# A change to a kernel

A Trainium2 kernel in raw Bass. Each change is traced through the code before it is run; then its result is given, and at the end why.

## The inputs

From the reference program:

~~~python
D_MODEL = 1024
BATCH = 1
SEQ = 256
DEPTH = 2
N_MIXERS = 2
N_CONV_LAYERS = (DEPTH + 1) // 2
N_MLA_LAYERS = DEPTH // 2
NORM_EPS = 1e-6
CONV_WIDTH = 31
MLA_HEADS = 16
QK_NOPE_DIM = 64
QK_ROPE_DIM = 32
V_HEAD_DIM = 64
Q_LORA_RANK = 384
KV_LORA_RANK = 256
ROPE_THETA = 10000.0
Q_BLOCK = 128
N_MEM = 256
XA_HEADS = 4
XA_HEAD_DIM = D_MODEL // XA_HEADS
N_GROUPS = 4
EXPERTS_PER_GROUP = 8
N_EXPERTS = N_GROUPS * EXPERTS_PER_GROUP
TOP_K_IN_GROUP = 2
EXPERT_FF = 256
kernel_name = "hybrid_conformer_mla_memxattn_hmoe"
_drawn_inputs = setup_inputs
def setup_inputs(seed: int = 0) -> dict:
    key = jax.random.key(seed)
    ks = iter(jax.random.split(key, 64))
    f32 = jnp.float32
    def w(shape, fan_in):
        return jax.random.normal(next(ks), shape, f32) * (fan_in ** -0.5)
    def gain(shape):
        return 1.0 + 0.01 * jax.random.normal(next(ks), shape, f32)
    def bias(shape, scale=0.01):
        return scale * jax.random.normal(next(ks), shape, f32)
    D = D_MODEL
    NC, NM, L = N_CONV_LAYERS, N_MLA_LAYERS, DEPTH
    x = jax.random.normal(next(ks), (BATCH, SEQ, D), f32)
    mem = jax.random.normal(next(ks), (BATCH, N_MEM, D), f32)
    offs = jax.random.randint(next(ks), (BATCH, 1), 0, 1024, dtype=jnp.int32)
    positions = (offs + jnp.arange(SEQ, dtype=jnp.int32)[None, :]).astype(jnp.int32)
    return {
        "x": x, "mem": mem, "positions": positions,
        "norm_mix": gain((L, D)),
        "conv_w_in": w((NC, D, 2 * D), D), "conv_b_in": bias((NC, 2 * D)),
        "conv_w_dw": w((NC, CONV_WIDTH, D), CONV_WIDTH), "conv_b_dw": bias((NC, D)),
        "conv_ln_g": gain((NC, D)), "conv_ln_b": bias((NC, D)),
        "conv_w_out": w((NC, D, D), D), "conv_b_out": bias((NC, D)),
        "mla_w_down": w((NM, D, Q_LORA_RANK + KV_LORA_RANK + QK_ROPE_DIM), D),
        "mla_q_norm": gain((NM, Q_LORA_RANK)),
        "mla_w_uq": w((NM, Q_LORA_RANK, MLA_HEADS * (QK_NOPE_DIM + QK_ROPE_DIM)), Q_LORA_RANK),
        "mla_kv_norm": gain((NM, KV_LORA_RANK)),
        "mla_w_ukv": w((NM, KV_LORA_RANK, MLA_HEADS * (QK_NOPE_DIM + V_HEAD_DIM)), KV_LORA_RANK),
        "mla_w_o": w((NM, MLA_HEADS * V_HEAD_DIM, D), MLA_HEADS * V_HEAD_DIM),
        "norm_xa": gain((L, D)), "norm_mem": gain((L, D)),
        "xa_wq": w((L, D, D), D), "xa_wkv": w((L, D, 2 * D), D), "xa_wo": w((L, D, D), D),
        "norm_ffn": gain((L, D)),
        "moe_w_grp": w((L, D, N_GROUPS), D), "moe_b_grp": bias((L, N_GROUPS)),
        "moe_w_exp": w((L, D, N_EXPERTS), D), "moe_b_exp": bias((L, N_EXPERTS)),
        "moe_w_gate": w((L, N_EXPERTS, D, EXPERT_FF), D),
        "moe_w_up": w((L, N_EXPERTS, D, EXPERT_FF), D),
        "moe_w_down": w((L, N_EXPERTS, EXPERT_FF, D), EXPERT_FF),
        "final_norm": gain((D,)),
    }
def setup_inputs(seed=0):
    import zlib
    import numpy as np
    out = dict(_drawn_inputs(seed))
    spreads = {}
    factors = {'norm_mix': 2.834,
     'conv_ln_b': 2.694,
     'mla_q_norm': 7.643,
     'mla_kv_norm': 5.954,
     'norm_xa': 6.237,
     'norm_mem': 5.718,
     'moe_b_grp': 3.142,
     'moe_b_exp': 3.007,
     'final_norm': 5.798}
    for name, (base, spread) in spreads.items():
        noise = np.random.default_rng([zlib.crc32(name.encode()), seed]).standard_normal(out[name].shape)
        drawn = base * np.exp(spread * noise) if base else spread * noise
        out[name] = __import__('jax').numpy.asarray(drawn.astype(out[name].dtype))
    for name, factor in factors.items():
        out[name] = (out[name] * factor).astype(out[name].dtype)
    return out
~~~

## The kernel

This version passes the check below. Parts that the changes do not touch are left out, as marked.

~~~python
from contextlib import ExitStack
import numpy as np
import concourse.bass as bass
from concourse import mybir
F32 = mybir.dt.float32
I32 = mybir.dt.int32
ALU = mybir.AluOpType
ACT = mybir.ActivationFunctionType
AX = mybir.AxisListType
P = 128
EPS = 1e-6
NEG = -1e30
# ... lines 13 to 22 left out
    def add(self, name, owner):
        self.n += 1
        self.count["filled"] += 1
        self.count[owner] += 1
        self.at[name] = {"n": self.n - 1, "owner": owner, "filled": self.count["filled"], "freed": self.count[owner]}
        self.order[self.n - 1] = name
# ... lines 29 to 109 left out
def trunk(nc, A, out):
    _, T, D = A["x"].shape
    TT = T // P
    KD = D // P
    W = A["conv_w_dw"].shape[1]
    NMEM = A["mem"].shape[1]
    QR = A["mla_q_norm"].shape[1]
    KVR = A["mla_kv_norm"].shape[1]
    ROPE = A["mla_w_down"].shape[2] - QR - KVR
    DOWN = QR + KVR + ROPE
    NOPE = VD = 64
    QKD = NOPE + ROPE
    H = A["mla_w_uq"].shape[2] // QKD
# ... lines 123 to 128 left out
    FF = A["moe_w_gate"].shape[3]
    HALF = 512
# ... lines 131 to 138 left out
    U_CIN = 0
# ... lines 140 to 161 left out
    tiles = Tiles()
    alt = ("dve", "act")
    tiles.add("prm", "dve")
    for j in range(4):
        tiles.add(f"n0_{j}", alt[j % 2])
    tiles.add("glu_0", "dve")
    for j in range(4):
        tiles.add(f"mem_{j}", alt[j % 2])
# ... lines 170 to 189 left out
    for l in range(2):
        if l == 1:
            for j in range(4):
                tiles.add(f"n4_{j}", alt[j % 2])
            for t in range(TT):
                tiles.add(f"dnA_{t}", "act")
                tiles.add(f"dnB_{t}", "act")
            for j in range(3):
                tiles.add(f"cT_{j}", alt[j % 2])
# ... lines 199 to 209 stand in the diff
                tiles.add(f"ms_{hd}", "dve")
            for hd in range(H):
                if hd + AHEAD < H:
                    tiles.add(f"ms_{hd + AHEAD}", "dve")
# ... lines 214 to 219 left out
        for j in range(4):
            tiles.add(f"nx{l}_{j}", alt[j % 2])
        for j in range(4):
            tiles.add(f"xq{l}_{j}", alt[j % 2])
# ... lines 224 to 235 left out
        for j in range(4):
            tiles.add(f"nf{l}_{j}", alt[j % 2])
# ... lines 238 to 241 left out
        before_moe.append(dict(tiles.count, mid=0, ga_dve=0, ga_act=0))
# ... lines 243 to 245 left out
    with ctx:
        def sb(name, shape, dt=F32):
            return ctx.enter_context(nc.sbuf_tensor(name, shape, dt))
        def sem(name):
            return ctx.enter_context(nc.semaphore(name))
        banks = [ctx.enter_context(nc.psum_tensor(f"bank{i}", [P, 512], F32)) for i in range(NBANK)]
        ring = sb("ring", [P, RING * UNIT])
        h = sb("h", [P, TT, D])
        xhat = sb("xhat", [P, TT, D])
# ... lines 255 to 261 stand in the diff
        ones = sb("ones", [P, P])
        mean_of = sb("mean_of", [P, P])
        slot_no = sb("slot_no", [P, SLOTS])
        slot_no_i = sb("slot_no_i", [P, SLOTS], I32)
        desc = sb("desc", [P, EG])
        causal = sb("causal", [P, 3 * P])
        router = sb("router", [P, 2, KD, G + E])
        router_b = sb("router_b", [P, 2, G + E])
# ... lines 270 to 276 stand in the diff
        most = sb("most", [P, 2], I32)
        gain_of = prmT[:, 0:KD * NA_ROWS].rearrange("p (k r) -> p k r", k=KD)
        conv_of = prmT[:, KD * NA_ROWS:].rearrange("p (k r) -> p k r", k=KD)
        R_MIX, R_XA, R_MEM, R_FFN = 0, 2, 4, 6
        R_BDW, R_LNG, R_LNB, R_BA, R_BG, R_QN, R_KVN = range(W, W + 7)
        prm_a = kv1[0:NA_ROWS, 0:D]
        prm_b = kv1[0:NB_ROWS, D:2 * D]
        def view(t, at, *shape):
            n = int(np.prod(shape))
            v = t[:, at:at + n]
            if len(shape) == 2:
                return v.rearrange("p (a b) -> p a b", a=shape[0])
            if len(shape) == 3:
                return v.rearrange("p (a b c) -> p a b c", a=shape[0], b=shape[1])
            return v
        xkT = [view(kv0, 0, KD, NMEM), view(kv1, 0, KD, NMEM)]
        xv = [view(kv0, 2048, 2, D), view(kv1, 2048, 2, D)]
        PADDED = W - 1 + T
        u_pad = view(scratch, 0, KD, PADDED)
        conv = view(scratch, 2304, KD, T)
        mem_rows = view(scratch, 4352, 2, D)
        conv_sq = view(scratch, 4352, KD, T)
        memT = [xhat[:, :, :].rearrange("p a b -> p (a b)").rearrange("p (k m) -> p k m", k=KD), view(scratch, 6400, KD, NMEM)]
        sig = view(scratch, 8448, 2, T)
        ln_rstd = view(scratch, 8960, T)
        ln_sum = view(scratch, 9216, T)
        pooled_tap = view(scratch, 9472, T)
        POOLED = 1
        xqT = view(scratch, 0, KD, T)
# ... lines 306 to 319 stand in the diff
        prob = view(scratch, DEPTH * 3 * P, DEPTH, 3 * P)
        probT = view(scratch, 7168, 2, 3 * P)
        xg = scratch[:, 0:KD * EG * SLOTS].rearrange("p (k e c) -> p k e c", k=KD, e=EG)
        pick = view(scratch, 2048, TT, EG * SLOTS)
        yslot = view(scratch, 2560, QUADS, D)
        put = view(scratch, 4608, QUADS, TT, P)
        hmid = view(scratch, 5120, QUADS, FF)
        gated = view(scratch, 5632, QUADS, FF)
        hmidT = view(scratch, 6144, FF // P, P)
        bank_filled, dve_freed, act_freed = sem("bank_filled"), sem("dve_freed"), sem("act_freed")
        unit_landed = [sem(f"unit_landed{i}") for i in range(RING)]
        rows_cleared, mem_landed, pos_landed, prm_landed, small_landed, row_landed = (
            sem("rows_cleared"),
            sem("mem_landed"), sem("pos_landed"), sem("prm_landed"), sem("small_landed"), sem("row_landed"))
        x_landed = [sem(f"x_landed{t}") for t in range(TT)]
        pool_step, consts_ready, bias_added = sem("pool_step"), sem("consts_ready"), sem("bias_added")
        rms_ready, normed = sem("rms_ready"), sem("normed")
        dve_step, act_step = sem("dve_step"), sem("act_step")
# ... lines 338 to 342 left out
        down_ready, roped, ktok_ready = sem("down_ready"), sem("roped"), sem("ktok_ready")
# ... lines 344 to 372 left out
        def wait_filled(eng, name):
            eng.wait_ge(bank_filled, tiles.at[name]["filled"])
            return banks[tiles.at[name]["n"] % NBANK]
# ... lines 376 to 380 left out
        def open_bank(pe, name):
            n = tiles.at[name]["n"]
            if n >= NBANK:
                wait_evac(pe, tiles.order[n - NBANK])
            return banks[n % NBANK]
# ... lines 386 to 444 left out
        def _(sp):
# ... lines 446 to 452 left out
            def load(i, src, *shape):
                slot_free(i)
                sp.dma_start(unit(i, *shape), src).then_inc(unit_landed[i % RING], 16)
            def by_channel(i, w, cols):
                load(i, w.rearrange("(p k) n -> p k n", k=KD)[:, :, cols:cols + 256], KD, 256)
            def k_by_p(i, w, f):
                for q in range(2):
                    src = w.rearrange("(k p) n -> p k n", p=P)[:, 4 * q:4 * q + 4, f * HALF:(f + 1) * HALF]
                    load(i + q, src, 4, HALF)
            def p_by_k(i, w, c0, n):
                for q in range(2):
                    src = w.rearrange("(p k) n -> p k n", k=KD)[:, 4 * q:4 * q + 4, c0:c0 + n]
                    load(i + q, src, 4, n)
            for t in range(TT):
# ... lines 467 to 473 stand in the diff
                            (prm_b[R_BDW:R_BDW + 1, :], A["conv_b_dw"]),
                            (prm_b[R_LNG:R_LNG + 1, :], A["conv_ln_g"]),
                            (prm_b[R_LNB:R_LNB + 1, :], A["conv_ln_b"]),
                            (prm_b[R_BA:R_BG + 1, :], A["conv_b_in"][0].rearrange("(r n) -> r n", r=2)),
# ... lines 478 to 483 stand in the diff
                if j == 1:
                    sp.dma_start(bcast_row[:, :], A["conv_b_out"].partition_broadcast(P)).then_inc(row_landed, 16)
                    sp.dma_start(pos_i[:, :], A["positions"][0].rearrange("(t p) -> p t", p=P),
                                 allow_slow_non_contiguous=True).then_inc(pos_landed, 16)
# ... lines 488 to 495 left out
            def keys(l):
                for j in range(4):
                    if l == 0 or j >= LATE_KEYS:
                        by_channel(U_XK[l][j], A["xa_wkv"][l], 256 * j)
# ... lines 500 to 507 left out
            def cross(l):
                if l == 0:
                    values(1, 0)
                for j in range(4):
                    by_channel(U_XQ[l] + j, A["xa_wq"][l], 256 * j)
# ... lines 513 to 516 left out
            def load_expert(s, what, group, slot):
                kind, quad, which, half = what
                if kind == "down":
                    ex = group * EG + (quad * QUAD + which)
                    src, dst = A["moe_w_down"][s.l, ex].rearrange("(k p) n -> p k n", p=P), unit(slot, FF // P, D)
                else:
                    ex = group * EG + (quad * QUAD + 2 * which)
                    src = A[f"moe_w_{kind}"][s.l, bass.ds(ex, 2)].rearrange("e (p k) n -> p e k n", k=KD)
                    src = src[:, :, half * KD // 2:(half + 1) * KD // 2, :]
                    dst = unit(slot, UNIT).rearrange("p (e k n) -> p e k n", e=2, k=KD // 2)
                sp.dma_start(dst, src).then_inc(s.landed[slot % RING], 16)
            def sweep(s, repeat=None):
# ... lines 529 to 532 left out
                for i, what in enumerate(FIRST_UNITS + late + TURN_UNITS[:RING]):
                    if what[0] == "key":
                        by_channel(U_XK[1][what[1]], A["xa_wkv"][1], 256 * what[1])
# ... lines 536 to 582 left out
            for t in range(TT):
                sp.wait_ge(normed, 14 + t + 1)
                sp.dma_start(out[0, t * P:(t + 1) * P, :], xhat[:, t, :]).then_inc(stored, 16)
            sp.wait_ge(stored, 16 * TT)
        @block.gpsimd
        def _(pool):
            n = 0
            def step(ins):
                nonlocal n
                n += 1
                ins.then_inc(pool_step, 1)
                pool.wait_ge(pool_step, n)
            nc.gpsimd.memset(prm_b[32:NB_ROWS, :], 0.0).then_inc(rows_cleared, 1)
            pool.wait_ge(rows_cleared, 1)
            nc.gpsimd.memset(ident[:, :], 0.0).then_inc(consts_ready, 1)
            pool.wait_ge(consts_ready, 1)
            nc.gpsimd.affine_select(out=ident[:, :], in_=ident[:, :], compare_op=ALU.not_equal, fill=1.0,
                                    base=0, pattern=[[-1, P]], channel_multiplier=1).then_inc(consts_ready, 1)
            pool.wait_ge(consts_ready, 2)
            nc.gpsimd.memset(stat[:, 63:64], EPS).then_inc(consts_ready, 1)
            pool.wait_ge(consts_ready, 3)
            step(nc.gpsimd.memset(ones[:, :], 1.0))
            step(nc.gpsimd.affine_select(out=before[:, :], in_=ones[:, :], compare_op=ALU.is_gt, fill=0.0,
# ... lines 606 to 612 left out
            for c in (0, 2):
                step(nc.gpsimd.affine_select(out=causal[:, c * P:(c + 1) * P], in_=causal[:, c * P:(c + 1) * P],
                                             compare_op=ALU.is_ge, fill=NEG, base=0, pattern=[[-1, P]],
                                             channel_multiplier=1))
# ... lines 617 to 623 stand in the diff
                if tap == 0:
                    step(nc.gpsimd.tensor_scalar(conv[:, POOLED, :], taps, w, conv_of[:, POOLED, R_BDW:R_BDW + 1], ALU.mult, ALU.add))
                else:
                    step(nc.gpsimd.tensor_scalar(pooled_tap, taps, w, None, ALU.mult))
# ... lines 628 to 636 left out
            for hd in range(H):
# ... lines 638 to 640 left out
                nc.gpsimd.tensor_scalar(pr[:, 0:P], pr[:, 0:P], stat[:, c:c + 1], None, ALU.mult).then_inc(m_part_ready, 1)
                pool.wait_ge(m_part_ready, hd + 1)
                nc.gpsimd.tensor_scalar(pr[:, P:3 * P], pr[:, P:3 * P], stat[:, c + 1:c + 2], None,
                                        ALU.mult).then_inc(m_prob_ready, 1)
        @block.scalar
        def _(act):
            def copy(dst, src):
                return nc.scalar.activation(dst, src, ACT.Copy)
            for dst, src in ((prm_a[R_MIX:R_MIX + 2, :], A["norm_mix"]), (prm_a[R_XA:R_XA + 2, :], A["norm_xa"]),
                             (prm_a[R_MEM:R_MEM + 2, :], A["norm_mem"]), (prm_a[R_FFN:R_FFN + 2, :], A["norm_ffn"])):
                act.dma_start(dst, src).then_inc(prm_landed, 16)
            act.wait_ge(rows_cleared, 1)
            act.dma_start(prm_b[0:W, :], A["conv_w_dw"][0]).then_inc(prm_landed, 16)
            n_steps = 0
            def root_mean_square(src, c, n, junk):
                nonlocal n_steps
                n_steps += 1
                nc.scalar.activation(junk, src, ACT.Square, accum_out=c).then_inc(act_step, 1)
                act.wait_ge(act_step, n_steps)
                return nc.scalar.activation(c, c, ACT.Sqrt, bias=stat[:, 63:64], scale=1.0 / n)
            def load_table(function):
                nonlocal n_steps
                n_steps += 1
                nc.scalar.activation(stat[:, 62:63], stat[:, 63:64], function).then_inc(act_step, 1)
                act.wait_ge(act_step, n_steps)
            def rms(i, src, t, junk):
                root_mean_square(src, stat[:, 2 * i + t + 1:2 * i + t + 2], D, junk).then_inc(rms_ready, 1)
            def gained(name, row):
                for j in (1, 3):
                    b = wait_filled(act, f"{name}_{j}")
                    for q in range(2):
                        k = 2 * j + q
                        ins = nc.scalar.activation(hT[:, k, :], b[:, q * T:(q + 1) * T], ACT.Copy,
# ... lines 674 to 679 stand in the diff
            wait_evac(act, "prm")
            gained("n0", R_MIX)
            act.wait_ge(mem_landed, 16)
            for t in range(TT):
# ... lines 684 to 701 left out
            def keys(l, j):
                b = wait_filled(act, f"xk{l}_{j}")
                evac(copy(xkT[l][:, 2 * j:2 * j + 2, :], b[:, :].rearrange("p (a b) -> p a b", a=2)), f"xk{l}_{j}")
            def values(l, f, t):
                b = wait_filled(act, f"xv{l}_{f}_{t}")
                evac(copy(xv[l][:, t, f * HALF:(f + 1) * HALF], b[:, :]), f"xv{l}_{f}_{t}")
# ... lines 708 to 721 left out
            evac(nc.scalar.activation(ln_rstd, b[:, 0:T], ACT.Sqrt, bias=stat[:, 63:64]), "var")
            for j in range(KD):
                act.wait_ge(ln_scaled, j // 4 + 1)
                nc.scalar.activation(hT[:, j, :], conv[:, j, :], ACT.Silu, bias=conv_of[:, j, R_LNB:R_LNB + 1],
                                     scale=conv_of[:, j, R_LNG:R_LNG + 1]).then_inc(swished, 1)
            keys(1, 3)
            def cross(l):
                i = 2 if l == 0 else 5
                prev = "cout" if l == 0 else "mw"
                for t in range(TT):
                    wait_evac(act, f"{prev}_{NH - 1}_{t}")
                    rms(i, h[:, t, :], t, xhat[:, t, :])
# ... lines 734 to 754 left out
            def route(l):
# ... lines 756 to 763 left out
                nc.scalar.activation(rt[:, 8:16], rt[:, 0:8], ACT.Exp).then_inc(route_exp, 1)
                act.wait_ge(route_diff, 2 * l + 2)
                nc.scalar.activation(rt[:, 18:20], rt[:, 16:18], ACT.Exp).then_inc(route_exp, 1)
                if l == 0:
                    values(1, 1, 1)
            def run_part(pl):
# ... lines 770 to 803 left out
                if pl.part == "prologue" and pl.repeat is None and pl.s.late:
                    for j in range(LATE_KEYS):
                        act.wait_ge(late_filled, j + 1)
                        copy(xkT[1][:, 2 * j:2 * j + 2, :], banks[LATE_BANK + j][:, :].rearrange("p (a b) -> p a b", a=2)).then_inc(late_kept, 1)
# ... lines 808 to 812 left out
            def moe(l):
# ... lines 814 to 823 left out
                load_table(ACT.Sqrt)
# ... lines 825 to 827 left out
            for t in range(TT):
                act.wait_ge(dve_freed, Place(sweeps[0][0], "epilogue").freed(f"sc1_{NH - 1}_{t}")[0])
                rms(4, h[:, t, :], t, xhat[:, t, :])
            gained("n4", R_MIX + 1)
            for t in range(TT):
                b = wait_filled(act, f"dnA_{t}")
                evac(copy(down[:, t, 0:HALF], b[:, :]), f"dnA_{t}")
                b = wait_filled(act, f"dnB_{t}")
                evac(copy(down[:, t, HALF:DOWN], b[:, 0:DOWN - HALF]), f"dnB_{t}")
                wait_evac(act, f"dnB_{t}")
                for q, (c0, c1) in enumerate(((0, QR), (QR, QR + KVR))):
                    root_mean_square(down[:, t, c0:c1], stat[:, 52 + 2 * t + q:53 + 2 * t + q], c1 - c0,
                                     squares_junk[:, 2 * t + q, 0:c1 - c0]).then_inc(down_rms_ready, 1)
            b = wait_filled(act, "cT_1")
            nc.scalar.activation(cT[:, 2, :], b[:, 0:T], ACT.Copy, scale=conv_of[:, 2, R_QN:R_QN + 1])
            evac(nc.scalar.activation(cT[:, 3, :], b[:, T:2 * T], ACT.Copy, scale=conv_of[:, 0, R_KVN:R_KVN + 1]), "cT_1")
# ... lines 844 to 846 left out
            load_table(ACT.Exp)
            for t in range(TT):
                for n in range(3):
                    b = wait_filled(act, f"uq_{n}_{t}")
                    evac(copy(qtok[:, t, n * HALF:(n + 1) * HALF], b[:, :]), f"uq_{n}_{t}")
            def heads(name, dst):
# ... lines 853 to 864 stand in the diff
                act.wait_ge(m_max_ready, hd + 1)
                if hd >= DEPTH:
                    wait_filled(act, f"mp_{hd - DEPTH}")
                for t in range(TT):
                    c = 32 + 4 * (hd % DEPTH) + t
                    a0, a1 = SPANS[t]
                    ins = nc.scalar.activation(prob[:, hd % DEPTH, a0:a1], score[:, hd % DEPTH, a0:a1], ACT.Exp,
                                               bias=stat[:, c:c + 1], scale=MSCALE, accum_out=stat[:, c + 2:c + 3])
# ... lines 873 to 875 left out
            for hd in range(H):
                if hd + 2 < H:
# ... lines 878 to 881 left out
                evac(copy(probT[:, hd % 2, :], b[:, 0:3 * P]), f"mp_{hd}")
                if hd % 2:
                    b = wait_filled(act, f"mo_{hd // 2}")
                    evac(copy(hT[:, hd // 2, :], b[:, 0:T]), f"mo_{hd // 2}")
# ... lines 886 to 889 left out
            for t in range(TT):
                act.wait_ge(dve_freed, Place(sweeps[1][0], "epilogue").freed(f"sc1_{NH - 1}_{t}")[0])
                rms(7, h[:, t, :], t, xhat[:, t, :])
        @block.vector
        def _(dve):
# ... lines 895 to 901 left out
            def step(ins):
                dve.wait_ge(dve_step, mark(ins))
            def norm(i, src, dst):
                for t in range(TT):
                    c = stat[:, 2 * i + t + 1:2 * i + t + 2]
                    dve.wait_ge(rms_ready, 2 * i + t + 1)
                    step(v.reciprocal(c, c))
                    v.tensor_scalar(dst[:, t, :], src[:, t, :], c, None, ALU.mult).then_inc(normed, 1)
            def gained(name, row):
                for j in (0, 2):
                    b = wait_filled(dve, f"{name}_{j}")
                    for q in range(2):
                        k = 2 * j + q
                        ins = v.tensor_scalar(hT[:, k, :], b[:, q * T:(q + 1) * T], gain_of[:, k, row:row + 1], None, ALU.mult)
                    evac(ins, f"{name}_{j}")
            def add_residual(name):
                for f in range(NH):
                    for t in range(TT):
# ... lines 920 to 928 stand in the diff
            dve.wait_ge(consts_ready, 4)
            done_tap = {}
            for m in range(KD // 2):
                for j in (2 * m, 2 * m + 1):
# ... lines 933 to 964 left out
            for q in range(2):
                s = conv[:, 4 * q:4 * q + 4, :]
                ins = v.tensor_tensor(s, s, b[:, 0:T].unsqueeze(1).to_broadcast([P, 4, T]), ALU.subtract)
# ... lines 968 to 974 left out
            for q in range(2):
                s = conv[:, 4 * q:4 * q + 4, :]
                v.tensor_tensor(s, s, ln_rstd.unsqueeze(1).to_broadcast([P, 4, T]), ALU.mult).then_inc(ln_scaled, 1)
            dve.wait_ge(pos_landed, 16)
            dve.wait_ge(consts_ready, 4)
            ang, full, r, rc = (rope_t[:, q, :, :] for q in range(4))
            posf = stat[:, 50:50 + TT]
# ... lines 982 to 989 left out
            src = full
            for c in (c1, c2, c3):
                step(v.scalar_tensor_tensor(out=r, in0=ang, scalar=-c, in1=src, op0=ALU.mult, op1=ALU.add))
                src = r
# ... lines 994 to 1004 left out
            def cross(l):
# ... lines 1006 to 1016 left out
                for hd in range(XH):
# ... lines 1018 to 1020 left out
                    v.tensor_tensor(xprob[:, hd, :, :], xprob[:, hd, :, :],
                                    su.unsqueeze(2).to_broadcast([P, TT, NMEM]), ALU.mult).then_inc(x_prob_ready, 1)
# ... lines 1023 to 1047 left out
            def route(l):
# ... lines 1049 to 1065 left out
                v.tensor_tensor(taken, group.unsqueeze(3).to_broadcast([P, TT, G, EG]),
                                chosen.unsqueeze(2).to_broadcast([P, TT, G, EG]), ALU.mult).then_inc(assigned, 1)
# ... lines 1068 to 1078 left out
                v.tensor_copy(rt[:, 39:40], rt[:, 38:39]).then_inc(routed, 1)
# ... lines 1080 to 1177 left out
            norm(4, h, xhat)
            gained("n4", R_MIX + 1)
            for t in range(TT):
                dve.wait_ge(down_rms_ready, 2 * (t + 1))
                c = stat[:, 52 + 2 * t:54 + 2 * t]
# ... lines 1183 to 1187 left out
            kr = down[:, :, QR + KVR:DOWN]
            HR = ROPE // 2
# ... lines 1190 to 1197 left out
            for j in (0, 2):
                b = wait_filled(dve, f"cT_{j}")
                ins = v.tensor_scalar(cT[:, 2 * j, :], b[:, 0:T], conv_of[:, 0 if j == 0 else 1, (R_QN if j == 0 else R_KVN):(R_QN if j == 0 else R_KVN) + 1], None, ALU.mult)
                if j == 0:
                    ins = v.tensor_scalar(cT[:, 1, :], b[:, T:2 * T], conv_of[:, 1, R_QN:R_QN + 1], None, ALU.mult)
# ... lines 1203 to 1208 stand in the diff
                sn = sin_t[:, t, :].unsqueeze(1).to_broadcast([P, H, HR])
                wait_evac(dve, f"uq_2_{t}")
                rotate(qh[:, t, :, NOPE:NOPE + HR], qh[:, t, :, NOPE + HR:QKD], cs, sn,
                       [rope_tmp[:, q, t, :, :] for q in range(4)]).then_inc(roped, 1)
            def heads(name, dst):
# ... lines 1214 to 1229 stand in the diff
                sc = score[:, hd % DEPTH, :]
                if hd >= DEPTH:
                    dve.wait_ge(m_exp_ready, hd - DEPTH + 1)
                evac(v.tensor_tensor(sc, b[:, 0:3 * P], causal[:, :], ALU.add), f"ms_{hd}")
                wait_evac(dve, f"ms_{hd}")
                c = 32 + 4 * (hd % DEPTH)
                v.tensor_reduce(out=stat[:, c:c + 1], in_=sc[:, 0:P], axis=AX.X, op=ALU.max)
                step(v.tensor_reduce(out=stat[:, c + 1:c + 2], in_=sc[:, P:3 * P], axis=AX.X, op=ALU.max))
                v.tensor_scalar(stat[:, c:c + 2], stat[:, c:c + 2], -MSCALE, None, ALU.mult).then_inc(m_max_ready, 1)
            m_max(0)
            m_max(1)
            for hd in range(H):
                dve.wait_ge(m_exp_ready, hd + 1)
                c = 34 + 4 * (hd % DEPTH)
                v.reciprocal(stat[:, c:c + 2], stat[:, c:c + 2]).then_inc(m_sum_ready, 1)
                if hd + 2 < H:
# ... lines 1246 to 1251 left out
            for t in range(TT):
                i = 7
                c = stat[:, 2 * i + t + 1:2 * i + t + 2]
                dve.wait_ge(rms_ready, 2 * i + t + 1)
                step(v.reciprocal(c, c))
                v.scalar_tensor_tensor(out=xhat[:, t, :], in0=h[:, t, :], scalar=c, in1=bcast_row[:, :],
                                       op0=ALU.mult, op1=ALU.mult).then_inc(normed, 1)
        @block.tensor
        def _(pe):
# ... lines 1261 to 1269 stand in the diff
                        ins = nc.tensor.transpose(bs[k // 2][:, o:o + P], rows[:, t, k::KD], ident[:, :])
                        if t == TT - 1 and k % 2:
                            fill(ins)
            def channel_major(name, u0, src, parts=range(4), copied=None):
                for j in parts:
                    b = open_bank(pe, f"{name}_{j}")
# ... lines 1276 to 1278 left out
                    for q in range(2):
                        for k in range(KD):
                            if copied and j == q == 0:
                                copied(k)
                            ins = mm(b[:, q * T:(q + 1) * T], lhsT=w[:, k, q * P:(q + 1) * P], rhs=src[:, k, :],
                                     start=(k == 0), stop=(k == KD - 1))
                    fill(ins)
            def token_tile(name, u0, src, f, t, copied=None):
                b = open_bank(pe, f"{name}_{f}_{t}")
                for k in range(KD):
# ... lines 1289 to 1292 left out
                    ins = mm(b[:, :], lhsT=src[:, k, t * P:(t + 1) * P], rhs=unit(u0 + k // 4, 4, HALF)[:, k % 4, :],
                             start=(k == 0), stop=(k == KD - 1))
                fill(ins)
            def token_major(name, u0, src, copied):
# ... lines 1297 to 1313 stand in the diff
                    i = U_CIN + 2 * (j // 2) + part
                    if j % 2 == 0:
                        wait_unit(pe, i)
                    w = unit(i, KD, 256)
                    c = (j % 2) * P
                    for k in range(KD):
                        if j == part == 0:
                            wait_evac(pe, f"n0_{k // 2}")
                        ins = mm(b[:, part * T:(part + 1) * T], lhsT=w[:, k, c:c + P], rhs=hT[:, k, :],
                                 start=(k == 0), stop=(k == KD - 1))
                fill(ins)
                if j == 0:
                    turn_rows("mem", mem_rows, 1)
# ... lines 1327 to 1337 left out
            b = open_bank(pe, "mu")
            pe.wait_ge(summed, 1)
            fill(mm(b[:, 0:T], lhsT=mean_of[:, :], rhs=ln_sum, start=True, stop=True))
            keys(1, 2)
            b = open_bank(pe, "var")
            pe.wait_ge(summed, 2)
            fill(mm(b[:, 0:T], lhsT=mean_of[:, :], rhs=ln_sum, start=True, stop=True))
            keys(1, 3)
            token_major("cout", U_COUT, hT, lambda k: pe.wait_ge(swished, k + 1))
            def cross(l):
# ... lines 1348 to 1350 left out
                turn_rows(f"nx{l}", xhat, i)
                channel_major(f"xq{l}", U_XQ[l], hT, copied=lambda k: wait_evac(pe, f"nx{l}_{k // 2}"))
                for hd in range(XH):
                    wait_evac(pe, f"xq{l}_{hd}")
                    b = open_bank(pe, f"xs{l}_{hd}")
# ... lines 1356 to 1359 left out
                    fill(ins)
                def probs_turned(hd):
                    b = open_bank(pe, f"xp{l}_{hd}")
                    pe.wait_ge(x_prob_ready, XH * l + hd + 1)
                    for c in range(2):
                        for t in range(TT):
                            ins = nc.tensor.transpose(b[:, c * T + t * P:c * T + (t + 1) * P],
                                                      xprob[:, hd, t, c * P:(c + 1) * P], ident[:, :])
# ... lines 1368 to 1381 left out
                token_major(f"xw{l}", U_XO[l], hT, lambda k: wait_evac(pe, f"xo{l}_{k // 2}"))
# ... lines 1383 to 1538 left out
            turn_rows("n4", xhat, 4)
            for t in range(TT):
                b = open_bank(pe, f"dnA_{t}")
                for k in range(KD):
# ... lines 1543 to 1547 left out
                    ins = mm(b[:, :], lhsT=hT[:, k, t * P:(t + 1) * P], rhs=unit(i, 4, HALF)[:, k % 4, :],
                             start=(k == 0), stop=(k == KD - 1))
                fill(ins)
                if t == 0:
                    wait_unit(pe, U_DOWN + 2)
                b = open_bank(pe, f"dnB_{t}")
                for k in range(KD):
                    ins = mm(b[:, 0:DOWN - HALF], lhsT=hT[:, k, t * P:(t + 1) * P],
                             rhs=unit(U_DOWN + 2, KD, DOWN - HALF)[:, k, :], start=(k == 0), stop=(k == KD - 1))
                fill(ins)
            n = (QR + KVR) // P
            bs = [open_bank(pe, f"cT_{j}") for j in range(-(-n // 2))]
            for t in range(TT):
                pe.wait_ge(down_ready, t + 1)
                for c in range(n):
                    o = (c % 2) * T + t * P
                    ins = nc.tensor.transpose(bs[c // 2][:, o:o + P], down[:, t, c * P:(c + 1) * P], ident[:, :])
                    if t == TT - 1 and (c % 2 or c == n - 1):
                        fill(ins)
            for t in range(TT):
                for n in range(3):
                    if t == 0:
                        wait_unit(pe, U_UQ + n)
                    b = open_bank(pe, f"uq_{n}_{t}")
                    for k in range(3):
                        if t == n == 0:
                            wait_evac(pe, f"cT_{k // 2}")
# ... lines 1575 to 1590 stand in the diff
                    wait_unit(pe, U_UKV + n // 2)
                for t in range(TT):
                    b = open_bank(pe, f"ukv_{n}_{t}")
                    for k in range(2):
                        c = (n % 2) * HALF
# ... lines 1596 to 1601 stand in the diff
            heads("kT", ktok)
            for j in (H // 2 - 2, H // 2 - 1):
                wait_evac(pe, f"qT_{j}")
                wait_evac(pe, f"kT_{j}")
            def scores(hd):
                b = open_bank(pe, f"ms_{hd}")
                mm(b[:, 0:P], lhsT=qhT[0:QKD, hd, 0:P], rhs=khT[0:QKD, hd, 0:P], start=True, stop=True)
                ins = mm(b[:, P:3 * P], lhsT=qhT[0:QKD, hd, P:2 * P], rhs=khT[0:QKD, hd, :], start=True, stop=True)
                fill(ins)
            for hd in range(AHEAD):
                scores(hd)
            for hd in range(H):
                if hd + AHEAD < H:
                    scores(hd + AHEAD)
                b = open_bank(pe, f"mp_{hd}")
                pe.wait_ge(m_prob_ready, hd + 1)
                for c in range(3):
                    ins = nc.tensor.transpose(b[:, c * P:(c + 1) * P], prob[:, hd % DEPTH, c * P:(c + 1) * P], ident[:, :])
                fill(ins)
                if hd % 2:
                    b = open_bank(pe, f"mo_{hd // 2}")
# ... lines 1623 to 1630 left out
                    fill(ins)
            token_major("mw", U_MO, hT, lambda k: wait_evac(pe, f"mo_{k}"))
# ... lines 1633 to 1655 left out
~~~

## The check

Each version is built for the chip and then run in the instruction-level simulator with its race detector on. The run must end, and the outputs must be finite and agree with the reference within bounds. A version can fail by a data race, a semaphore race, a deadlock, NaN or inf, wrong values, a read of memory that it has not written, or a refusal by the build. The simulator fills memory that was never written with NaN and refuses most reads of bytes that still belong to an earlier tile.

## Change 1, to the kernel above

~~~diff
--- before.py
+++ after.py
@@ -199,11 +199,11 @@
             for t in range(TT):
                 for n in range(3):
                     tiles.add(f"uq_{n}_{t}", "act")
-            for j in range(H // 2):
-                tiles.add(f"qT_{j}", alt[j % 2])
             for n in range(4):
                 for t in range(TT):
                     tiles.add(f"ukv_{n}_{t}", alt[t % 2])
+            for j in range(H // 2):
+                tiles.add(f"qT_{j}", alt[j % 2])
             for j in range(H // 2):
                 tiles.add(f"kT_{j}", alt[j % 2])
             for hd in range(AHEAD):
@@ -255,7 +255,7 @@
         hT = sb("hT", [P, KD, T])
         kv0 = sb("kv0", [P, 4096])
         kv1 = sb("kv1", [P, 4096])
-        scratch = sb("scratch", [P, 9856])
+        scratch = sb("scratch", [P, 9984])
         bcast_row = sb("bcast_row", [P, D])
         ident = sb("ident", [P, P])
         before = sb("before", [P, P])
@@ -270,7 +270,7 @@
         NA_ROWS, NB_ROWS = 8, W + 7
         prmT = sb("prmT", [P, KD * (NA_ROWS + NB_ROWS)])
         stat = sb("stat", [P, 64])
-        rt = sb("rt", [P, 1024])
+        rt = sb("rt", [P, 512])
         pos_i = sb("pos_i", [P, TT], I32)
         rope_t = sb("rope_t", [P, 6, TT, ROPE // 2])
         rope_i = sb("rope_i", [P, TT, ROPE // 2], I32)
@@ -306,14 +306,15 @@
         xprob = view(scratch, 2048, XH, TT, NMEM)
         xprobT = view(scratch, 4096, 2, 2 * T)
         qtok = view(scratch, 0, TT, H * QKD)
-        ktok = qtok
+        ktok = [hT[:, :, :].rearrange("p k t -> p (k t)")[:, 0:H * QKD], view(scratch, 7168, H * QKD)]
         qhT = view(scratch, 3072, H, T)
         khT = view(kv0, 0, H, T)
         vtok = xhat
         down = view(scratch, 7168, TT, DOWN)
-        cT = view(scratch, 8512, 5, T)
+        cT = view(scratch, 8704, 5, T)
         rope_tmp = scratch[:, 3072:3072 + 4 * TT * H * (ROPE // 2)].rearrange(
             "p (n t h r) -> p n t h r", n=4, t=TT, h=H)
+        shared_key = view(rt, 0, TT, ROPE)
         squares_junk = view(scratch, 5120, 2 * TT, 384)
         DEPTH = 4
         score = view(scratch, 0, DEPTH, 3 * P)
@@ -467,7 +468,6 @@
                 sp.dma_start(h[:, t, :], A["x"][0, t * P:(t + 1) * P, :]).then_inc(x_landed[t], 16)
             w_in = A["conv_w_in"][0]
             for j in range(4):
-                by_channel(U_CIN + 2 * j, w_in, 256 * j)
                 if j == 0:
                     sp.wait_ge(rows_cleared, 1)
                     for dst, src in (
@@ -478,6 +478,7 @@
                             (prm_b[R_QN:R_QN + 1, 0:QR], A["mla_q_norm"]),
                             (prm_b[R_KVN:R_KVN + 1, 0:KVR], A["mla_kv_norm"])):
                         sp.dma_start(dst, src).then_inc(prm_landed, 16)
+                by_channel(U_CIN + 2 * j, w_in, 256 * j)
                 by_channel(U_CIN + 2 * j + 1, w_in, D + 256 * j)
                 if j == 0:
                     sp.dma_start(mem_rows, A["mem"][0].rearrange("(t p) d -> p t d", p=P)).then_inc(mem_landed, 16)
@@ -617,7 +618,7 @@
             inv = 1.0 / (np.float32(10000.0) ** (np.arange(0, ROPE, 2, dtype=np.float32) / np.float32(ROPE)))
             for i in range(ROPE // 2):
                 step(nc.gpsimd.memset(rope_t[:, 0, :, i:i + 1], float(np.float32(inv[i]))))
-            nc.gpsimd.memset(stat[:, 62:63], 0.0).then_inc(consts_ready, 1)
+            nc.gpsimd.memset(stat[:, 61:62], 0.0).then_inc(consts_ready, 1)
             wait_evac(pool, f"glu_{POOLED}")
             for tap in range(W):
                 taps, w = u_pad[:, POOLED, tap:tap + T], conv_of[:, POOLED, tap:tap + 1]
@@ -674,6 +675,7 @@
                                                    scale=gain_of[:, k, row:row + 1])
                     evac(ins, f"{name}_{j}")
             act.wait_ge(consts_ready, 3)
+            load_table(ACT.Sqrt)
             for t in range(TT):
                 act.wait_ge(x_landed[t], 16)
                 rms(0, h[:, t, :], t, xhat[:, t, :])
@@ -853,12 +855,13 @@
                 for j in range(1, H // 2, 2):
                     b = wait_filled(act, f"{name}_{j}")
                     evac(copy(dst[0:QKD, 2 * j:2 * j + 2, :], b[0:QKD, :].rearrange("p (a b) -> p a b", a=2)), f"{name}_{j}")
-            heads("qT", qhT)
+            act.wait_ge(ktok_ready, TT)
             for n in range(4):
                 b = wait_filled(act, f"ukv_{n}_1")
                 src = b[:, :].rearrange("p (h c) -> p h c", h=4)
-                copy(ktok[:, 1, :].rearrange("p (h c) -> p h c", h=H)[:, 4 * n:4 * n + 4, 0:NOPE], src[:, :, 0:NOPE])
+                copy(ktok[1].rearrange("p (h c) -> p h c", h=H)[:, 4 * n:4 * n + 4, 0:NOPE], src[:, :, 0:NOPE])
                 evac(copy(vtok[:, 1, 4 * n * VD:4 * (n + 1) * VD].rearrange("p (h c) -> p h c", h=4), src[:, :, NOPE:]), f"ukv_{n}_1")
+            heads("qT", qhT)
             heads("kT", khT)
             SPANS = [(0, P), (P, 3 * P)]
             def m_exp(hd):
@@ -920,9 +923,9 @@
                         b = wait_filled(dve, f"{name}_{f}_{t}")
                         s = h[:, t, f * HALF:(f + 1) * HALF]
                         evac(v.tensor_tensor(s, s, b[:, :], ALU.add), f"{name}_{f}_{t}")
+            norm(0, h, xhat)
             b = wait_filled(dve, "prm")
             evac(v.tensor_copy(prmT[:, :], b[:, 0:KD * (NA_ROWS + NB_ROWS)]), "prm")
-            norm(0, h, xhat)
             wait_evac(dve, "prm")
             gained("n0", R_MIX)
             norm(1, mem_rows, mem_rows)
@@ -1203,6 +1206,11 @@
                 evac(ins, f"cT_{j}")
             dve.wait_ge(sincos_ready, 2)
             step(rotate(kr[:, :, 0:HR], kr[:, :, HR:ROPE], cos_t, sin_t, [rope_tmp[:, q, :, 0, :] for q in range(4)]))
+            kh = [ktok[t].rearrange("p (h c) -> p h c", h=H) for t in range(TT)]
+            wait_filled(dve, "cT_2")
+            step(v.tensor_copy(shared_key, kr))
+            for t in range(TT):
+                v.tensor_copy(kh[t][:, :, NOPE:QKD], shared_key[:, t:t + 1, :].to_broadcast([P, H, ROPE])).then_inc(ktok_ready, 1)
             qh = qtok.rearrange("p t (h c) -> p t h c", h=H)
             for t in range(TT):
                 cs = cos_t[:, t, :].unsqueeze(1).to_broadcast([P, H, HR])
@@ -1214,16 +1222,12 @@
                 for j in range(0, H // 2, 2):
                     b = wait_filled(dve, f"{name}_{j}")
                     evac(v.tensor_copy(dst[0:QKD, 2 * j:2 * j + 2, :], b[0:QKD, :].rearrange("p (a b) -> p a b", a=2)), f"{name}_{j}")
-            heads("qT", qhT)
-            kh = ktok.rearrange("p t (h c) -> p t h c", h=H)
-            wait_filled(dve, f"qT_{H // 2 - 1}")
-            for t in range(TT):
-                v.tensor_copy(kh[:, t, :, NOPE:QKD], kr[:, t, :].unsqueeze(1).to_broadcast([P, H, ROPE])).then_inc(ktok_ready, 1)
             for n in range(4):
                 b = wait_filled(dve, f"ukv_{n}_0")
                 src = b[:, :].rearrange("p (h c) -> p h c", h=4)
-                v.tensor_copy(kh[:, 0, 4 * n:4 * n + 4, 0:NOPE], src[:, :, 0:NOPE])
+                v.tensor_copy(kh[0][:, 4 * n:4 * n + 4, 0:NOPE], src[:, :, 0:NOPE])
                 evac(v.tensor_copy(vtok[:, 0, 4 * n * VD:4 * (n + 1) * VD].rearrange("p (h c) -> p h c", h=4), src[:, :, NOPE:]), f"ukv_{n}_0")
+            heads("qT", qhT)
             heads("kT", khT)
             def m_max(hd):
                 b = wait_filled(dve, f"ms_{hd}")
@@ -1261,9 +1265,11 @@
             mm = nc.tensor.matmul
             def fill(ins):
                 ins.then_inc(bank_filled, 1)
-            def turn_rows(name, rows, i):
+            def turn_rows(name, rows, i, between=None):
                 bs = [open_bank(pe, f"{name}_{j}") for j in range(4)]
                 for t in range(TT):
+                    if t and between:
+                        between()
                     pe.wait_ge(normed, 2 * i + t + 1)
                     for k in range(KD):
                         o = (k % 2) * T + t * P
@@ -1297,17 +1303,18 @@
                 for f in range(NH):
                     for t in range(TT):
                         token_tile(name, u0 + 2 * f, src, f, t, copied)
+            def turn_parameters(b):
+                pe.wait_ge(prm_landed, 16 * 11)
+                for k in range(KD):
+                    nc.tensor.transpose(b[:, k * NA_ROWS:(k + 1) * NA_ROWS], prm_a[:, k::KD], ident[0:NA_ROWS, 0:NA_ROWS])
+                o = KD * NA_ROWS
+                for k in range(KD):
+                    ins = nc.tensor.transpose(b[:, o + k * NB_ROWS:o + (k + 1) * NB_ROWS], prm_b[:, k * P:(k + 1) * P],
+                                              ident[0:NB_ROWS, 0:NB_ROWS])
+                fill(ins)
             pe.wait_ge(consts_ready, 2)
-            pe.wait_ge(prm_landed, 16 * 11)
-            b = open_bank(pe, "prm")
-            for k in range(KD):
-                nc.tensor.transpose(b[:, k * NA_ROWS:(k + 1) * NA_ROWS], prm_a[:, k::KD], ident[0:NA_ROWS, 0:NA_ROWS])
-            o = KD * NA_ROWS
-            for k in range(KD):
-                ins = nc.tensor.transpose(b[:, o + k * NB_ROWS:o + (k + 1) * NB_ROWS], prm_b[:, k * P:(k + 1) * P],
-                                          ident[0:NB_ROWS, 0:NB_ROWS])
-            fill(ins)
-            turn_rows("n0", xhat, 0)
+            prm_bank = open_bank(pe, "prm")
+            turn_rows("n0", xhat, 0, between=lambda: turn_parameters(prm_bank))
             for j in range(KD):
                 b = open_bank(pe, f"glu_{j}")
                 for part in range(2):
@@ -1575,16 +1582,14 @@
                         ins = mm(b[:, :], lhsT=cT[:, k, t * P:(t + 1) * P], rhs=unit(U_UQ + n, 3, HALF)[:, k, :],
                                  start=(k == 0), stop=(k == 2))
                     fill(ins)
-            pe.wait_ge(roped, TT)
             def heads(name, rows):
                 for j in range(H // 2):
                     b = open_bank(pe, f"{name}_{j}")
                     for q in range(2):
                         for t in range(TT):
                             c = (2 * j + q) * QKD
-                            ins = nc.tensor.transpose(b[0:QKD, q * T + t * P:q * T + (t + 1) * P], rows[:, t, c:c + QKD], ident[:, :])
+                            ins = nc.tensor.transpose(b[0:QKD, q * T + t * P:q * T + (t + 1) * P], rows[t][:, c:c + QKD], ident[:, :])
                     fill(ins)
-            heads("qT", qtok)
             wait_evac(pe, "cT_2")
             for n in range(4):
                 if n % 2 == 0:
@@ -1596,6 +1601,8 @@
                         ins = mm(b[:, :], lhsT=cT[:, 3 + k, t * P:(t + 1) * P], rhs=unit(U_UKV + n // 2, 2, D)[:, k, c:c + HALF],
                                  start=(k == 0), stop=(k == 1))
                     fill(ins)
+            pe.wait_ge(roped, TT)
+            heads("qT", [qtok[:, t, :] for t in range(TT)])
             pe.wait_ge(ktok_ready, TT)
             for t in range(TT):
                 wait_evac(pe, f"ukv_3_{t}")
~~~

### Trace

1. Hunks in order.
 - Tile table: the `ukv` tiles move ahead of `qT`.
 - `scratch` grows from 9856 to 9984 words; `rt` shrinks from 1024 to 512.
 - `ktok` becomes a list: the first 1536 words of `hT`, and `scratch` 7168..8704. `cT` moves from 8512 to 8704; `shared_key` is new, at `rt` 0..64.
 - SP: the first `by_channel` now follows the parameter loads.
 - Pool: the memset carrying the fourth `consts_ready` goes to `stat` column 61 instead of 62.
 - ACT: a new `load_table(ACT.Sqrt)`; later `wait_ge(ktok_ready, TT)`, with the ukv copies before `heads("qT")`.
 - DVE: `norm(0)` before the `prm` evacuation; shared rope key and `ktok` writes before the query rotation; ukv before qT.
 - PE: `turn_rows` gains `between`, which holds the parameter transposes; qT transposes and the `roped` wait follow the ukv matmuls.

2. Does the table agree with every engine's order? The table has uq (6, act), ukv (8), qT (8), kT (8). PE opens uq, ukv, qT, kT. For ACT the sequence is uq, `ukv_0_1`..`ukv_3_1`, qT_1,3,5,7, then kT odd; `alt[t % 2]` gives t=1 to act. DVE takes `ukv_0_0`..`ukv_3_0`, qT_0,2,4,6, then kT even. All `filled` and `freed` numbers follow the same sequences, so no wait names another tile's count.

3. Is the first fill still `prm`? `prm_bank` is opened as n=0 and n0_0..n0_3 as 1..4. At t=0 `turn_rows` issues transposes but fills nothing, since fill needs `t == TT - 1`. At t=1 `between()` runs first, giving `bank_filled` = 1 for prm; n0_0..3 give 2..5. The table says prm 1 and n0 2..5. The interleaved transposes lie in other banks, and each 128-column quarter of an n0 bank is written once, so nothing accumulates.

4. Can this start-up deadlock? PE needs `normed` 1, then `prm_landed` 176, then `normed` 2. DVE `norm(0)` needs only `rms_ready` 1 and 2, from ACT, which computes both before `wait_evac(act, "prm")`. DVE then waits for the prm fill, which PE reaches after `normed` 1. There is no cycle. `prm_landed` counts 4+1 loads on ACT and 6 on SP: 11 × 16 = 176. SP's reordering keeps `wait_ge(rows_cleared, 1)` ahead of the loads into `prm_b`, and Pool reaches that increment first without waiting for anyone.

5. New `load_table(ACT.Sqrt)`: it reads `stat[:, 63:64]` and writes column 62. EPS in column 63 is Pool's third `consts_ready` increment, and `act.wait_ge(consts_ready, 3)` stands directly above. Would the Pool memset of column 62 race with it? It would have, being only the fourth increment, but that memset now names column 61. Printed columns in use are 1..16, 32..47, 50..55, 62 and 63; 61 is not among them. `load_table` never reads 62 before writing it. The `n_steps` counter goes up with the increment, so later waits on `act_step` shift together. Uses of 61 or 62 in omitted lines cannot be checked.

6. Scratch map in the MLA part: qtok 0..3072; rope_tmp 3072..5120; squares_junk 5120..6656; qhT 3072..7168; ktok[1] 7168..8704; down 7168..8512; cT 8704 + 1280 = 9984, exactly the new size. At the old 8512, cT would have lain under ktok[1]; the move closes that. The two sizes change the total by +128 − 512 words per partition, so space does not grow.

7. Is `down` overwritten while somebody needs it? Readers include ACT's squares, DVE's scaling in place, the PE transposes, DVE's rotation and its `shared_key` copy.
 - ACT's squares finish before `down_rms_ready`, on which DVE waits.
 - PE's last transpose belongs to cT_2, whose fill DVE awaits by `wait_filled(dve, "cT_2")`; MATMULs complete in order, as the Trainium skill's tensor engine page states.
 - The rotation of `kr` is inside `step`, and `step(v.tensor_copy(shared_key, kr))` waits for the copy's completion before either `kh` write.
 
 Without the staging copy, the t=1 write would destroy kr as it was read; it reads `rt` instead.

8. Is `hT` free for ktok[0]? Its readers are the dnA/dnB matmuls, all issued before the cT transposes. The cT_2 fill covers them. The words run 0..1536 of KD × T = 2048. The next writer is ACT's mo copy, after `mo_0` is filled, which PE issues after the kT transposes. That window is closed on both ends.

9. ACT writes ktok[1] columns 0:NOPE over old `down` bytes. Its wait `ktok_ready` ≥ 2 follows both DVE `kh` copies, so the kr read is finished too. DVE's t=0 columns are in hT, written by DVE alone. For n=0, heads 0..3 are written; for n=3, heads 12..15: with rope columns for all 16 heads, all 1536 words per t are written before PE passes `ktok_ready` 2 and `wait_evac` of `ukv_3_0`, `ukv_3_1`.

10. Could the ACT wait close a cycle? DVE's `ktok` writes need cT_2 filled and `sincos_ready` 2, neither depending on uq or ukv. The line giving `sincos_ready` is omitted, but DVE already waited for it before rotating, and ACT's uq copies precede its new wait. DVE next waits on `uq_2_t`, evacuated by ACT before that wait. PE in ukv waits for banks freed by these, and by `wait_unit` for its weights. With eight banks, `ukv_0_0` would need cT_1 and `ukv_3_1` would need uq_2_1 or an earlier tile, all evacuated independently of qT; NBANK's value is not printed.

11. Moved `roped` wait: the ukv matmuls read `cT[:, 3 + k]` only. cT[3] is ACT's cT_1, awaited in the uq loop (`k // 2` reaches 1), and cT[4] is cT_2, awaited by the line above. qT transposes still follow `pe.wait_ge(roped, TT)`. qhT covers rope_tmp, whose last DVE reads end before `roped` 2, then PE fill, then evacuation: ordered.

12. Later overlaps: score and prob (0..3072) cover qtok, read last by qT transposes that precede `ms_0`. probT 7168..7936 covers ktok[1]; ACT writes it after `mp_0` is filled, behind all kT transposes. vtok is xhat, last read by the n4 transposes, before any ukv fill.

13. `rt` at 512: printed slices reach column 64, and `taken` is 2·4·8 = 64 words. Other slices are omitted, so the upper end is not visible. Shared_key's reuse falls between the two routes, and its reads end before PE can go on to layer 1's routing.

14. Operands: `rows[t][:, c:c + QKD]` is a 2-D SBUF slice for both lists; the broadcast of `shared_key[:, t:t + 1, :]` has shape [P, 16, 32], matching the destination. DVE and ACT only touch SBUF and PSUM here.

15. Nothing printed fails. The riskiest access is the DVE write of ktok[1] over `down`, closed by the stepped `shared_key` copy and `wait_filled(dve, "cT_2")`. What remains is the unseen extent of `rt` and use of stat column 61. The forecast is a pass.

Verdict before the run: it passes the check (chance of passing: 86 in 100).

### Result

The version passed the check.

## Why change 1 passed

A near version failed with a data race:

~~~text
RaceCondition: Single-core race (core 0)
WRITE(stat) without proper synchronization with prior op WRITE(stat) which is Activation instruction #6, but this WRITE is only synchronized with Activation instructions through #0.
Prior Instruction I-1353 : ACT Activation wait:S[consts_ready]>=3 out=[dt.float32@stat_set+62:[[64, 128], [1, 1]]] in=[dt.float32@stat_set+63:[[64, 128], [1, 1]], 0, 1, 0] func=ActivationFunctionType.Sqrt  update:S[act_step]++1
Current Instruction I-1151 :  PL Memset wait:S[pool_step]>=26 out=[dt.float32@stat_set+62:[[64, 128], [1, 1]]] mode=Const constant=0  update:S[consts_ready]++1
~~~

From that version to this one:

~~~diff
--- before.py
+++ after.py
@@ -619,5 +619,5 @@
             for i in range(ROPE // 2):
                 step(nc.gpsimd.memset(rope_t[:, 0, :, i:i + 1], float(np.float32(inv[i]))))
-            nc.gpsimd.memset(stat[:, 62:63], 0.0).then_inc(consts_ready, 1)
+            nc.gpsimd.memset(stat[:, 61:62], 0.0).then_inc(consts_ready, 1)
             wait_evac(pool, f"glu_{POOLED}")
             for tap in range(W):
~~~

The easiest place to break was the column that `load_table` uses as a sink. The added `load_table(ACT.Sqrt)` writes `stat[:, 62:63]` after only `act.wait_ge(consts_ready, 3)`. That wait covers its input: the EPS memset of column 63 is the third increment.

Pool's later memset carries the fourth increment, so ACT has not waited for it. Pool does not wait for ACT before issuing it either. The near version left that memset on column 62. The message pairs exactly these two: ACT Activation I-1353 (`consts_ready` >= 3, output `stat_set+62`) and Pool Memset I-1151 (`pool_step` >= 26, same output, incrementing `consts_ready`).

This version writes `stat[:, 61:62]` instead, so the two writes share no bytes, while the fourth increment still serves `dve.wait_ge(consts_ready, 4)`. The deciding rule comes from the message: two engines' writes to the same bytes need an ordering.

The passing kernel also had the column-62 memset, but its printed `load_table` calls come much later. Likely they were ordered through DVE's wait for four increments and the banks filled and freed after it; no message names that chain.

In `load_table` column 62 is only an output. Whether the near version's race would change any value on a chip is not run.

The trace in hindsight. The forecast was right, and step 5 decided it: it found the conflict on column 62 and the move to column 61.

Step 7 has one false clause: "the t=1 write would destroy kr as it was read". `kr` for t=1 lies at 7168 + 672 + 640 = 8480 to 8512. Head 13's rope columns in `ktok[1]` start at 7168 + 13·96 + 64 = 8480, the same 32 words, so they would receive their own values. The t=0 part is at 7808, which head 6 covers; the t=0 copy that reads it would come before, with no wait between the two.

Steps 5 and 13 left open unseen uses of column 61 and of `rt` above 512 words; step 10 did not know NBANK. The pass settles these for this version's build and for this run's race and deadlock checks; the run is no proof for the chip.

To carry over. When a dummy or table-load instruction is moved earlier, check its output column as well as its input: look for an initialising write by another engine that a lower semaphore count does not cover.
